# A change to a kernel

A Trainium2 kernel in Tile for eight cores. Each change is traced through the code before it is run; then its result is given, and at the end why.

## The inputs

From the reference program:

~~~python
D_MODEL = 1024
BATCH = 1
SEQ = 1024
DEPTH = 1
CHUNK = 128
SG_HEADS = 8
SG_WIDTH = D_MODEL
SG_HEAD_DIM = SG_WIDTH // SG_HEADS
CV_WIDTH = D_MODEL
CV_K = 31
FFN_DIM = 2816
FFN_K = 3
EPS = 1e-6
IN_COLS = 2 * SG_WIDTH + 2 * CV_WIDTH + 2 * D_MODEL
kernel_name = "hybrid_gmlp_conformer_convffn_encoder"
_drawn_inputs = setup_float32
def setup_float32(seed: int = 0) -> dict:
    key = jax.random.key(0)
    ks = jax.random.split(key, 20)
    f32 = jnp.float32
    L, D = DEPTH, D_MODEL
    def nrm(k, shape, scale):
        return jax.random.normal(k, shape, f32) * scale
    return {
        "x": jax.random.normal(ks[0], (BATCH, SEQ, D), f32),
        "norm1_g": 1.0 + nrm(ks[1], (L, D), 0.02),
        "w_in": nrm(ks[2], (L, D, IN_COLS), D ** -0.5),
        "sg_ln_g": 1.0 + nrm(ks[3], (L, SG_WIDTH), 0.02),
        "sg_ln_b": nrm(ks[4], (L, SG_WIDTH), 0.02),
        "sg_w": nrm(ks[5], (L, SG_HEADS, CHUNK, CHUNK), CHUNK ** -0.5),
        "sg_b": 1.0 + nrm(ks[6], (L, SG_HEADS, CHUNK), 0.1),
        "w_a_out": nrm(ks[7], (L, SG_WIDTH, D), SG_WIDTH ** -0.5),
        "cv_dw_w": nrm(ks[8], (L, CV_K, CV_WIDTH), CV_K ** -0.5),
        "cv_dw_b": nrm(ks[9], (L, CV_WIDTH), 0.02),
        "cv_ln_g": 1.0 + nrm(ks[10], (L, CV_WIDTH), 0.02),
        "cv_ln_b": nrm(ks[11], (L, CV_WIDTH), 0.02),
        "w_b_out": nrm(ks[12], (L, CV_WIDTH, D), CV_WIDTH ** -0.5),
        "w_o": nrm(ks[13], (L, D, D), D ** -0.5),
        "norm2_g": 1.0 + nrm(ks[14], (L, D), 0.02),
        "w_up": nrm(ks[15], (L, D, 2 * FFN_DIM), D ** -0.5),
        "ffn_dw_w": nrm(ks[16], (L, FFN_K, FFN_DIM), FFN_K ** -0.5),
        "ffn_dw_b": nrm(ks[17], (L, FFN_DIM), 0.02),
        "w_down": nrm(ks[18], (L, FFN_DIM, D), FFN_DIM ** -0.5),
        "final_g": 1.0 + nrm(ks[19], (D,), 0.02),
    }
def setup_float32(seed=0):
    import zlib
    import numpy as np
    out = dict(_drawn_inputs(seed))
    spreads = {}
    factors = {'norm1_g': 3.482,
     'sg_ln_g': 8.0,
     'sg_ln_b': 8.0,
     'cv_dw_b': 18.937,
     'cv_ln_g': 62.352,
     'cv_ln_b': 64.0,
     'norm2_g': 12.288,
     'ffn_dw_b': 16.894,
     'final_g': 8.047,
     'sg_b': 3.819}
    for name, (base, spread) in spreads.items():
        noise = np.random.default_rng([zlib.crc32(name.encode()), seed]).standard_normal(out[name].shape)
        drawn = base * np.exp(spread * noise) if base else spread * noise
        out[name] = __import__('jax').numpy.asarray(drawn.astype(out[name].dtype))
    for name, factor in factors.items():
        out[name] = (out[name] * factor).astype(out[name].dtype)
    return out
def setup_inputs():
    return {k: jnp.asarray(v).astype(jnp.bfloat16) for k, v in setup_float32(0).items()}
~~~

## The kernel

This version passes the check below. Lines that stand in the diff are not repeated here, as marked.

~~~python
from contextlib import ExitStack
import concourse.bass as bass
import concourse.tile as tile
from concourse import mybir
from concourse.masks import make_identity
BF = mybir.dt.bfloat16
F32 = mybir.dt.float32
ACT = mybir.ActivationFunctionType
OP = mybir.AluOpType
ALL = ("core_a", "core_b", "hbm")
GROUPS = [list(range(8))]
P = 128
EPS = 1e-6
MB = [128, 128, 96]
def input_shard_spec():
    return {
        "cv_dw_w": (None, None, ALL),
        "cv_dw_b": (None, ALL),
        "ffn_dw_w": (None, None, ALL),
        "ffn_dw_b": (None, ALL),
        "x": (None, ALL, None),
    }
def kernel(tc: tile.TileContext, ins: dict, outs: list) -> None:
    nc = tc.nc
    out = outs[0]
    V, A, G, PE, SP = nc.vector, nc.scalar, nc.gpsimd, nc.tensor, nc.sync
    pid = SP.partition_id()
    with ExitStack() as ctx:
# ... lines 29 to 36 stand in the diff
            return ov.tile(list(shape), dt, name=name, offset=int(kb * 1024))
# ... lines 38 to 71 stand in the diff
        SP.dma_start(out=sgw[:], in_=ins["sg_w"][0].rearrange("h i j -> i h j"))
        sgb = T([1, 1024], BF, "sgb")
        SP.dma_start(out=sgb[:], in_=ins["sg_b"][0].rearrange("h i -> (h i)").unsqueeze(0))
        gB, bB = O([P, 1024], BF, "gB", 22.5), O([P, 1024], BF, "bB", 24.5)
        SP.dma_start(out=gB[:], in_=ins["sg_ln_g"].broadcast_to([P, 1024]))
        SP.dma_start(out=bB[:], in_=ins["sg_ln_b"].broadcast_to([P, 1024]))
        cg, cb, g2 = (T([P, 8], BF, n) for n in ("cg", "cb", "g2"))
        for t, n in ((cg, "cv_ln_g"), (cb, "cv_ln_b"), (g2, "norm2_g")):
            SP.dma_start(out=t[:], in_=ins[n][0].rearrange("(k p) -> p k", p=P))
        wa, wb, wo = (T([P, 8, 1024], BF, n) for n in ("wa", "wb", "wo"))
        def load_rows(w, name):
            v = ins[name][0].rearrange("(r p) c -> p r c", p=P)
# ... lines 84 to 157 stand in the diff
                s = sems.pop()
                n = cc.remote_dma_broadcast_einops(dst, src, remote_sem=s, **kw)
                cc.wait_inc(s, n, acquire=[dst])
            def a2a(dst, src):
                send(dst, src, rearrange="R p S f -> S p R f")
            def ag(dst, src):
                send(dst, src, repeat="R p f -> S p R f")
            def rstd(ssq, n):
                t = rot.tile([P, 1], F32, name="rs_t")
                if n == 2:
                    G.tensor_scalar(t[:], ssq[:, 0:1], ssq[:, 1:2], EPS, OP.add, OP.add)
                else:
                    G.tensor_scalar(t[:], ssq[:, 0:1], EPS, None, OP.add)
# ... lines 171 to 210 stand in the diff
                    PE.matmul(
                        pm[:].rearrange("p (r t) -> p r t", r=4),
                        win_ag[:, k, gi, :],
                        nr[:, t * 4 : (t + 1) * 4, k, :],
# ... lines 215 to 235 stand in the diff
                    PE.matmul(pm[:], nr[:, c, k, :], w[:, k, :], start=(k == 0), stop=(k == 7))
# ... lines 237 to 243 stand in the diff
                pc = MM()
                for i in range(8):
                    for b in range(4):
                        PE.matmul(
                            pc[32 * b : 32 * b + 32, :],
                            cw[:, b * 8 + i, :],
                            X[:, b, i + t * 512 : i + t * 512 + 512],
                            start=(i == 0),
                            stop=(i == 7),
                            tile_position=(0, 32 * b),
                        )
                sl = slice(t * 4, t * 4 + 4)
                pv = pc[:].rearrange("p (s t) -> p s t", s=4)
                A.activation(csend[:, sl, :], pv, ACT.Identity, bias=cvb[:, 0:1])
# ... lines 258 to 265 stand in the diff
                PE.matmul(pstat[:, s, 1:2], csq[:, s, :], ones[:, 0:1], start=True, stop=True)
# ... lines 267 to 277 stand in the diff
                V.bn_stats(st[:, i, :], vr[:, 1024 + i * 512 : 1536 + i * 512])
            V.bn_aggr(mv[:], st[:])
            rv = rstd(mv[:, 1:2], 1)
            vn = T([P, 1024], BF, "vn")
# ... lines 282 to 287 stand in the diff
                for j in range(4):
                    h = i * 4 + j
                    o = pm[:, j * P : (j + 1) * P]
# ... lines 291 to 323 stand in the diff
            V.tensor_tensor(sm[:, 2:3], sm[:, 0:1], sm[:, 0:1], OP.mult)
# ... lines 325 to 339 stand in the diff
                V.tensor_tensor(cn[:, sl, :], cn[:, sl, :], rb[:, 1:2, :].to_broadcast([P, 4, P]), OP.subtract)
                for r in range(q * 4, q * 4 + 4):
                    A.activation(ct[:, r, :], cn[:, r, :], ACT.Tanh, bias=cbh[:, r : r + 1], scale=cgh[:, r : r + 1])
                    V.tensor_scalar(cy[:, r, :], cn[:, r, :], cgh[:, r : r + 1], cbh[:, r : r + 1], OP.mult, OP.add)
                for r in range(q * 4, q * 4 + 4, 2):
# ... lines 345 to 428 stand in the diff
                for i in range(2):
                    for r in range(8):
                        PE.matmul(
                            py[i][:],
                            arecv[b][:m, r, :],
                            wd[b][:m, r, i * 512 : (i + 1) * 512],
                            start=(b == 0 and r == 0),
                            stop=(b == 2 and r == 7),
                        )
# ... lines 438 to 450 stand in the diff
~~~

## The check

Each version is built for the chip and then run in the instruction-level simulator with its race detector on. The run must end, and the outputs must be finite and agree with the reference within bounds. A version can fail by a data race, a semaphore race, a deadlock, NaN or inf, wrong values, a read of memory that it has not written, or a refusal by the build. The simulator fills memory that was never written with NaN and refuses most reads of bytes that still belong to an earlier tile. Tile gives a tile its slot at its first write; tiles of one tag take their slots in the order in which the code first writes them, while other ready work may be reordered; a deadlock over slots is found when the kernel is built.

## Change 1, to the kernel above

~~~diff
--- before.py
+++ after.py
@@ -29,8 +29,8 @@
         sb = ctx.enter_context(tc.sbuf_pool(name="sb", bufs=1))
         ov = ctx.enter_context(tc.sbuf_pool(name="ov", bufs=1))
         rot = ctx.enter_context(tc.sbuf_pool(name="rot", bufs=2))
-        ps = ctx.enter_context(tc.psum_pool(name="ps", bufs=7))
-        pst = ctx.enter_context(tc.psum_pool(name="pst", bufs=1))
+        ps = ctx.enter_context(tc.psum_pool(name="ps", bufs=6))
+        pst = ctx.enter_context(tc.psum_pool(name="pst", bufs=2))
         def T(shape, dt, name):
             return sb.tile(list(shape), dt, name=name)
         def O(shape, dt, name, kb):
@@ -38,34 +38,37 @@
         def MM(shape=(P, 512)):
             return ps.tile(list(shape), F32, tag="mm", name="mm")
         def TP():
-            return pst.tile([P, 8, P], BF, tag="tp", name="tp")
+            return pst.tile([P, 4, P], BF, tag="tp", name="tp")
         nrecv = T([P, 8, 1024], BF, "nrecv")
         uvrecv = T([P, 8, 256], BF, "uvrecv")
         grecv = T([P, 8, 256], BF, "grecv")
         crecv = T([P, 8, P], BF, "crecv")
         srecv = T([P, 8, 2], F32, "srecv")
+        r1c = T([P, 8, 1], F32, "r1c")
+        rrow = [T([1, 8, 2, P], BF, f"rrow{i}") for i in range(2)]
         arecv = [T([P, 8, P], BF, f"arecv{b}") for b in range(3)]
-        recvs = [nrecv, uvrecv, grecv, crecv, srecv, *arecv]
+        recvs = [nrecv, uvrecv, grecv, crecv, srecv, r1c, *rrow, *arecv]
         w_in = ins["w_in"]
         xo = T([P, 1024], BF, "xo")
         for i in range(2):
             SP.dma_start(out=xo[:, i * 512 : (i + 1) * 512], in_=ins["x"][0, :, i * 512 : (i + 1) * 512])
         g1 = T([P, 8], BF, "g1")
-        A.dma_start(out=g1[:], in_=ins["norm1_g"][0].rearrange("(k p) -> p k", p=P))
+        SP.dma_start(out=g1[:], in_=ins["norm1_g"][0].rearrange("(k p) -> p k", p=P))
         win_ag = O([P, 8, 2, P], BF, "win_ag", 0)
         win_uv = O([P, 8, 256], BF, "win_uv", 4)
         win_gg = O([P, 8, 256], BF, "win_gg", 8)
         def wslice(c0, n, k0, k1):
             return w_in[0, k0 * P : k1 * P, bass.ds(pid * n + c0, n)].rearrange("(k p) c -> p k c", p=P)
-        for gi, c0 in ((1, 3072), (0, 2048)):
-            SP.dma_start(out=win_ag[:, :, gi, :], in_=wslice(c0, 128, 0, 8))
         for k0 in (0, 4):
-            SP.dma_start(out=win_uv[:, k0 : k0 + 4, :], in_=wslice(0, 256, k0, k0 + 4))
+            for gi, c0 in ((1, 3072), (0, 2048)):
+                SP.dma_start(out=win_ag[:, k0 : k0 + 4, gi, :], in_=wslice(c0, 128, k0, k0 + 4))
         taps = T([32, P], BF, "taps")
         G.memset(taps[:], 0.0)
         SP.dma_start(out=taps[0:31, :], in_=ins["cv_dw_w"][0])
         cvb = T([P, 1], BF, "cvb")
         SP.dma_start(out=cvb[:], in_=ins["cv_dw_b"].rearrange("o c -> c o"))
+        for k0 in (0, 4):
+            SP.dma_start(out=win_uv[:, k0 : k0 + 4, :], in_=wslice(0, 256, k0, k0 + 4))
         for k0 in (0, 4):
             SP.dma_start(out=win_gg[:, k0 : k0 + 4, :], in_=wslice(4096, 256, k0, k0 + 4))
         sgw = O([P, 8, P], BF, "sgw", 20.5)
@@ -84,74 +87,28 @@
             for r in range(8):
                 SP.dma_start(out=w[:, r, :], in_=v[:, r, :])
         load_rows(wa, "w_a_out")
-        load_rows(wb, "w_b_out")
-        load_rows(wo, "w_o")
-        wup = T([P, 8, 704], BF, "wup")
-        for k0 in range(0, 8, 2):
-            for i in range(2):
-                SP.dma_start(
-                    out=wup[:, k0 : k0 + 2, i * 352 : (i + 1) * 352],
-                    in_=ins["w_up"][0, k0 * P : (k0 + 2) * P, bass.ds(pid * 352 + i * 2816, 352)].rearrange(
-                        "(k p) c -> p k c", p=P
-                    ),
-                )
-        fw, fb = T([P, 3, 3], BF, "fw"), T([P, 3], BF, "fb")
-        for b in range(3):
-            m = MB[b]
-            SP.dma_start(out=fw[:m, b, :], in_=ins["ffn_dw_w"][0, :, b * P : b * P + m].rearrange("k c -> c k"))
-            SP.dma_start(out=fb[:m, b : b + 1], in_=ins["ffn_dw_b"][:, b * P : b * P + m].rearrange("o c -> c o"))
-        fg = T([P, 1024], BF, "fg")
-        SP.dma_start(out=fg[:], in_=ins["final_g"][:].unsqueeze(0).broadcast_to([P, 1024]))
-        wd = [T([P, 8, 1024], BF, "wd0"), wa, None]
-        wdv = ins["w_down"][0].rearrange("(r f) c -> f r c", r=8)
-        def load_wd(b):
-            for r in range(8):
-                SP.dma_start(out=wd[b][: MB[b], r, :], in_=wdv[b * P : b * P + MB[b], r, :])
-        load_wd(0)
+        warm = T([P, 512], BF, "warm")
+        V.memset(warm[:], 0.0)
+        wact = T([P, 1], F32, "wact")
+        V.memset(wact[:], 0.0)
+        A.activation(wact[:], wact[:], ACT.Gelu_apprx_tanh)
         ident = T([P, P], BF, "ident")
         make_identity(nc, ident[:])
+        mhalf = T([P, 1], F32, "mhalf")
+        G.memset(mhalf[:], -0.5)
+        ones = T([P, P], BF, "ones")
+        G.memset(ones[:], 1.0)
         identf = T([P, P], F32, "identf")
         V.tensor_copy(identf[:], ident[:])
-        ones = T([P, P], BF, "ones")
-        G.memset(ones[:], 1.0)
-        onesf = T([P, P], F32, "onesf")
-        G.memset(onesf[:], 1.0)
         hT = O([P, 1056], BF, "hT", 26.5)
         G.memset(hT[:, 0:15], 0.0)
         G.memset(hT[:, 1039:1056], 0.0)
-        e4 = T([P, 32], BF, "e4")
-        for j in range(4):
-            V.tensor_copy(e4[32 * j : 32 * j + 32, :], ident[32 * j : 32 * j + 32, 32 * j : 32 * j + 32])
-        wsc = MM((P, 4, 8))
-        for b in range(4):
-            for j in range(4):
-                PE.matmul(
-                    wsc[32 * j : 32 * j + 32, b, :],
-                    taps[:, 32 * b : 32 * b + 32],
-                    ident[0:32, 8 * j : 8 * j + 8],
-                    start=True,
-                    stop=True,
-                    tile_position=(0, 32 * j),
-                )
-        cw = T([P, 32, 32], BF, "cw")
-        V.scalar_tensor_tensor(
-            cw[:],
-            e4[:].unsqueeze(1).to_broadcast([P, 32, 32]),
-            0.5,
-            wsc[:].rearrange("p b i -> p (b i)").unsqueeze(2).to_broadcast([P, 32, 32]),
-            OP.mult,
-            OP.mult,
-        )
-        g1f, g2f = T([P, 8], F32, "g1f"), T([P, 8], F32, "g2f")
-        V.tensor_copy(g1f[:], g1[:])
-        G.tensor_copy(g2f[:], g2[:])
-        cgh, cbh = T([P, 8], F32, "cgh"), T([P, 8], F32, "cbh")
-        V.tensor_scalar(cgh[:], cg[:], 0.5, None, OP.mult)
-        V.tensor_scalar(cbh[:], cb[:], 0.5, None, OP.mult)
-        mhalf = T([P, 1], F32, "mhalf")
-        G.memset(mhalf[:], -0.5)
+        def warmup(n):
+            pm = MM()
+            for _ in range(n):
+                PE.matmul(pm[:], warm[:, 0:P], warm[:], start=True, stop=True)
         NAG = 4
-        nsems = 2 * NAG + 4 + 3 + 2
+        nsems = 2 * NAG + 3 + 4 + 3 + 2
         with tc.collective(replica_groups=GROUPS, shared_outs=[t[:] for t in recvs], sems=nsems) as cc:
             sems = list(cc.sems)
             def send(dst, src, **kw):
@@ -171,40 +128,83 @@
                 r = rot.tile([P, 1], F32, name="rs_r")
                 G.tensor_tensor(r[:], t[:], mhalf[:], OP.pow)
                 return r
-            def sumsq(src, dst, eng):
-                if eng is A:
-                    junk = rot.tile([P, 512], BF, name="junk")
-                    A.activation(junk[:], src, ACT.Square, scale=1.0 / 32, accum_out=dst)
-                else:
-                    junk = rot.tile([P, 512], BF, name="junkv")
-                    V.scalar_tensor_tensor(junk[:], src, 1.0 / 1024, src, OP.mult, OP.mult, accum_out=dst)
-            def norm_T_ag(src, ssq, g, nn, nsend):
-                r = rstd(ssq, 2)
-                V.tensor_scalar(nn[:, 0:512], src[:, 0:512], r[:], None, OP.mult)
-                A.activation(nn[:, 512:1024], src[:, 512:1024], ACT.Copy, scale=r[:])
+            def sumsq(src, dst):
+                junk = rot.tile([P, 512], BF, name="junk")
+                A.activation(junk[:], src, ACT.Square, scale=1.0 / 32, accum_out=dst)
+            nsend = T([P, 8, P], BF, "nsend")
+            nfl = nsend[:].rearrange("p a b -> p (a b)")
+            def transposes(src, h):
                 tp = TP()
-                for k in range(8):
-                    PE.transpose(tp[:, k, :], nn[:, k * P : (k + 1) * P], ident[:])
-                for q in range(NAG):
-                    for k in range(q * 8 // NAG, (q + 1) * 8 // NAG):
-                        if k % 2 == 0:
-                            V.tensor_scalar(nsend[:, k, :], tp[:, k, :], g[:, k : k + 1], None, OP.mult)
-                        else:
-                            A.activation(nsend[:, k, :], tp[:, k, :], ACT.Copy, scale=g[:, k : k + 1])
-                    sl = slice(q * 1024 // NAG, (q + 1) * 1024 // NAG)
-                    ag(nrecv[:, :, sl], nsend[:].rearrange("p a b -> p (a b)")[:, sl])
+                for k in range(4):
+                    PE.transpose(tp[:, k, :], src[:, (h * 4 + k) * P : (h * 4 + k + 1) * P], ident[:])
+                return tp
+            def send_T(src, g, h):
+                tp = transposes(src, h)
+                n = NAG // 2
+                w = 4 // n
+                for q in range(n):
+                    k0 = h * 4 + q * w
+                    V.tensor_tensor(
+                        nsend[:, k0 : k0 + w, :],
+                        tp[:, q * w : (q + 1) * w, :],
+                        g[:, k0 : k0 + w].unsqueeze(2).to_broadcast([P, w, P]),
+                        OP.mult,
+                    )
+                    sl = slice(k0 * P, (k0 + w) * P)
+                    ag(nrecv[:, :, sl], nfl[:, sl])
+            def send_row(r, dst):
+                pr = MM((1, P))
+                PE.matmul(pr[:], r[:], identf[:], start=True, stop=True)
+                rs = rot.tile([1, 2, P], BF, name="rs_row")
+                V.tensor_copy(rs[:, 0, :], pr[:])
+                V.tensor_tensor(rs[:, 1, :], pr[:], rs[:, 0, :], OP.subtract)
+                ag(dst[:].rearrange("o r a t -> o r (a t)"), rs[:].rearrange("o a t -> o (a t)"))
+            Rb = T([P, 1024], F32, "Rb")
+            def bcast_row(row):
+                for t in range(2):
+                    pr = MM()
+                    for a in range(2):
+                        PE.matmul(
+                            pr[:].rearrange("p (r t) -> p r t", r=4),
+                            ones[0:1, :],
+                            row[:, t * 4 : (t + 1) * 4, a, :],
+                            start=(a == 0),
+                            stop=(a == 1),
+                        )
+                    A.copy(Rb[:, t * 512 : (t + 1) * 512], pr[:])
             nr = nrecv[:].rearrange("p r (k t) -> p r k t", k=8)
+            warmup(6)
+            for h in range(2):
+                send_T(xo, g1, h)
             ss1 = T([P, 2], F32, "ss1")
-            sumsq(xo[:, 0:512], ss1[:, 0:1], V)
-            sumsq(xo[:, 512:1024], ss1[:, 1:2], A)
-            nn = T([P, 1024], BF, "nn")
-            nsend = T([P, 8, P], BF, "nsend")
-            norm_T_ag(xo, ss1, g1f, nn, nsend)
-            wsT = O([P, 8, P], BF, "wsT", 28.75)
-            tp = TP()
-            for h in range(8):
-                PE.transpose(tp[:, h, :], sgw[:, h, :], ident[:])
-            V.tensor_copy(wsT[:], tp[:])
+            for i in range(2):
+                sumsq(xo[:, i * 512 : (i + 1) * 512], ss1[:, i : i + 1])
+            r1 = rstd(ss1, 2)
+            send_row(r1, rrow[0])
+            ag(r1c[:], r1[:])
+            wsc = MM((P, 4, 8))
+            for b in range(4):
+                for j in range(4):
+                    PE.matmul(
+                        wsc[32 * j : 32 * j + 32, b, :],
+                        taps[:, 32 * b : 32 * b + 32],
+                        ident[0:32, 8 * j : 8 * j + 8],
+                        start=True,
+                        stop=True,
+                        tile_position=(0, 32 * j),
+                    )
+            e4 = T([P, 32], BF, "e4")
+            for j in range(4):
+                G.tensor_copy(e4[32 * j : 32 * j + 32, :], ident[32 * j : 32 * j + 32, 32 * j : 32 * j + 32])
+            cw = T([P, 32, 32], BF, "cw")
+            V.scalar_tensor_tensor(
+                cw[:],
+                e4[:].unsqueeze(1).to_broadcast([P, 32, 32]),
+                0.5,
+                wsc[:].rearrange("p b i -> p (b i)").unsqueeze(2).to_broadcast([P, 32, 32]),
+                OP.mult,
+                OP.mult,
+            )
             acc = {(gi, t): MM() for t in range(2) for gi in (1, 0)}
             for k in range(8):
                 for (gi, t), pm in acc.items():
@@ -215,21 +215,62 @@
                         start=(k == 0),
                         stop=(k == 7),
                     )
+                if k == 3:
+                    bcast_row(rrow[0])
             X = O([P, 4, 1032], BF, "X", 12)
             for t in range(2):
+                sl = slice(t * 512, (t + 1) * 512)
+                gr = rot.tile([P, 512], F32, name="gr")
+                V.tensor_tensor(gr[:], acc[1, t][:], Rb[:, sl], OP.mult)
+                ar = rot.tile([P, 512], F32, name="ar")
+                V.tensor_tensor(ar[:], acc[0, t][:], Rb[:, sl], OP.mult)
                 tg = rot.tile([P, 512], BF, name="tg")
-                A.activation(tg[:], acc[1, t][:], ACT.Tanh, scale=0.5)
+                A.activation(tg[:], gr[:], ACT.Tanh, scale=0.5)
                 V.scalar_tensor_tensor(
-                    hT[:, 15 + t * 512 : 15 + (t + 1) * 512], tg[:], 1.0, acc[0, t][:], OP.add, OP.mult
+                    hT[:, 15 + t * 512 : 15 + (t + 1) * 512], tg[:], 1.0, ar[:], OP.add, OP.mult
                 )
-            hv = hT[:]
             for j in range(4):
                 for b in range(4):
-                    eng = G if (j + b) % 2 else A
-                    eng.dma_start(
+                    SP.dma_start(
                         out=X[32 * j : 32 * j + 32, b, 0:1031],
                         in_=hT[32 * b : 32 * b + 32, 8 * j : 8 * j + 1031],
                     )
+            load_rows(wb, "w_b_out")
+            load_rows(wo, "w_o")
+            wup = T([P, 8, 704], BF, "wup")
+            for k0 in range(0, 8, 2):
+                for i in range(2):
+                    SP.dma_start(
+                        out=wup[:, k0 : k0 + 2, i * 352 : (i + 1) * 352],
+                        in_=ins["w_up"][0, k0 * P : (k0 + 2) * P, bass.ds(pid * 352 + i * 2816, 352)].rearrange(
+                            "(k p) c -> p k c", p=P
+                        ),
+                    )
+            fw, fb = T([P, 3, 3], BF, "fw"), T([P, 3], BF, "fb")
+            for b in range(3):
+                m = MB[b]
+                SP.dma_start(out=fw[:m, b, :], in_=ins["ffn_dw_w"][0, :, b * P : b * P + m].rearrange("k c -> c k"))
+                SP.dma_start(out=fb[:m, b : b + 1], in_=ins["ffn_dw_b"][:, b * P : b * P + m].rearrange("o c -> c o"))
+            fg = T([P, 1024], BF, "fg")
+            SP.dma_start(out=fg[:], in_=ins["final_g"][:].unsqueeze(0).broadcast_to([P, 1024]))
+            wd = [T([P, 8, 1024], BF, "wd0"), wa, None]
+            wdv = ins["w_down"][0].rearrange("(r f) c -> f r c", r=8)
+            def load_wd(b):
+                for r in range(8):
+                    SP.dma_start(out=wd[b][: MB[b], r, :], in_=wdv[b * P : b * P + MB[b], r, :])
+            load_wd(0)
+            wsT = O([P, 8, P], BF, "wsT", 28.75)
+            for h in range(2):
+                tp = TP()
+                for k in range(4):
+                    PE.transpose(tp[:, k, :], sgw[:, h * 4 + k, :], ident[:])
+                V.tensor_copy(wsT[:, h * 4 : h * 4 + 4, :], tp[:])
+            fwf, fbf = T([P, 3, 3], F32, "fwf"), T([P, 3], F32, "fbf")
+            cgh, cbh = T([P, 8], F32, "cgh"), T([P, 8], F32, "cbh")
+            V.tensor_scalar(cgh[:], cg[:], 0.5, None, OP.mult)
+            V.tensor_scalar(cbh[:], cb[:], 0.5, None, OP.mult)
+            r1h = T([P, 8], F32, "r1h")
+            V.tensor_scalar(r1h[:], r1c[:, :, 0], 0.5, None, OP.mult)
             def natural(w, c):
                 pm = MM((P, 256))
                 for k in range(8):
@@ -237,7 +278,7 @@
                 return pm
             uvsend = O([P, 8, 256], BF, "uvsend", 30.75)
             for c in range(8):
-                A.activation(uvsend[:, c, :], natural(win_uv, c)[:], ACT.Gelu_apprx_tanh)
+                A.activation(uvsend[:, c, :], natural(win_uv, c)[:], ACT.Gelu_apprx_tanh, scale=r1c[:, c, :])
             a2a(uvrecv[:], uvsend[:])
             csend, csq = T([P, 8, P], BF, "csend"), T([P, 8, P], BF, "csq")
             for t in range(2):
@@ -258,8 +299,9 @@
                 V.tensor_tensor(csq[:, sl, :], csend[:, sl, :], csend[:, sl, :], OP.mult)
             a2a(crecv[:], csend[:])
             gsend = T([P, 8, 256], BF, "gsend")
-            for c in range(4):
-                A.activation(gsend[:, c, :], natural(win_gg, c)[:], ACT.Tanh, scale=0.5)
+            def gate(c):
+                A.activation(gsend[:, c, :], natural(win_gg, c)[:], ACT.Tanh, scale=r1h[:, c : c + 1])
+            gate(0)
             pstat = MM((P, 8, 2))
             for s in range(8):
                 PE.matmul(pstat[:, s, 0:1], csend[:, s, :], ones[:, 0:1], start=True, stop=True)
@@ -267,11 +309,9 @@
             ssend = T([P, 8, 2], F32, "ssend")
             V.tensor_copy(ssend[:], pstat[:])
             a2a(srecv[:], ssend[:])
-            for c in range(4, 8):
-                A.activation(gsend[:, c, :], natural(win_gg, c)[:], ACT.Tanh, scale=0.5)
-            a2a(grecv[:], gsend[:])
-            wd[2] = O([P, 8, 1024], BF, "wd2", 0)
-            load_wd(2)
+            gate(1)
+            gate(2)
+            gate(3)
             st, mv = T([P, 2, 6], F32, "st"), T([P, 2], F32, "mv")
             vr = uvrecv[:].rearrange("p a b -> p (a b)")
             for i in range(2):
@@ -282,6 +322,8 @@
             V.tensor_scalar(vn[:], vr[:, 1024:2048], mv[:, 0:1], rv[:], OP.subtract, OP.mult)
             V.tensor_tensor(vn[:], vn[:], gB[:], OP.mult)
             V.tensor_tensor(vn[:], vn[:], bB[:], OP.add)
+            gate(4)
+            gate(5)
             sgu = T([P, 1024], BF, "sgu")
             for i in range(2):
                 pm = MM()
@@ -291,33 +333,6 @@
                     PE.matmul(o, wsT[:, h, :], vn[:, h * P : (h + 1) * P], start=True, stop=False)
                     PE.matmul(o, sgb[:, h * P : (h + 1) * P], ones[0:1, :], start=False, stop=True)
                 V.tensor_tensor(sgu[:, i * 512 : (i + 1) * 512], vr[:, i * 512 : (i + 1) * 512], pm[:], OP.mult)
-            def transpose8(src, dst):
-                tp = TP()
-                for r in range(8):
-                    PE.transpose(tp[:, r, :], src[:, r * P : (r + 1) * P], ident[:])
-                V.tensor_copy(dst[:, 0:4, :], tp[:, 0:4, :])
-                A.copy(dst[:, 4:8, :], tp[:, 4:8, :])
-            sguT = T([P, 8, P], BF, "sguT")
-            transpose8(sgu, sguT)
-            def rowmm(lhs, w):
-                res = []
-                for i in range(2):
-                    pm = MM()
-                    for r in range(8):
-                        PE.matmul(pm[:], lhs[:, r, :], w[:, r, i * 512 : (i + 1) * 512], start=(r == 0), stop=(r == 7))
-                    res.append(pm)
-                return res
-            m1 = O([P, 1024], F32, "m1", 20.5)
-            for i, pm in enumerate(rowmm(sguT, wa)):
-                V.scalar_tensor_tensor(
-                    m1[:, i * 512 : (i + 1) * 512].rearrange("p (r c) -> p r c", r=2),
-                    grecv[:, i * 2 : (i + 1) * 2, :],
-                    1.0,
-                    pm[:].rearrange("p (r c) -> p r c", r=2),
-                    OP.add,
-                    OP.mult,
-                )
-            load_wd(1)
             tot, sm = T([P, 2], F32, "tot"), T([P, 4], F32, "sm")
             V.tensor_reduce(tot[:], srecv[:].rearrange("p r f -> p f r"), mybir.AxisListType.X, OP.add)
             V.tensor_scalar(sm[:, 0:2], tot[:], 1.0 / 1024, None, OP.mult)
@@ -325,15 +340,46 @@
             V.tensor_tensor(sm[:, 3:4], sm[:, 1:2], sm[:, 2:3], OP.subtract)
             V.tensor_scalar(sm[:, 3:4], sm[:, 3:4], 0.0, None, OP.max)
             rc = rstd(sm[:, 3:4], 1)
+            gate(6)
+            gate(7)
+            a2a(grecv[:], gsend[:])
+            wd[2] = O([P, 8, 1024], BF, "wd2", 0)
+            load_wd(2)
+            def evac(tp, dst, h, eng=V):
+                if eng is A:
+                    A.copy(dst[:, h * 4 : h * 4 + 4, :], tp[:])
+                else:
+                    V.tensor_copy(dst[:, h * 4 : h * 4 + 4, :], tp[:])
+            sguT = T([P, 8, P], BF, "sguT")
+            for h in range(2):
+                evac(transposes(sgu, h), sguT, h, A)
             dgs = T([P, 2, P], F32, "dgs")
             V.tensor_scalar(dgs[:, 0, :], identf[:], rc[:], None, OP.mult)
             V.tensor_scalar(dgs[:, 1, :], dgs[:, 0, :], sm[:, 0:1], None, OP.mult)
+            onesf = T([P, P], F32, "onesf")
+            G.memset(onesf[:], 1.0)
             pb = MM((P, 2, P))
             PE.matmul(pb[:], onesf[:], dgs[:], start=True, stop=True)
             rb = T([P, 2, P], BF, "rb")
             V.tensor_copy(rb[:], pb[:])
+            def rowmm(lhs, w, i):
+                pm = MM()
+                for r in range(8):
+                    PE.matmul(pm[:], lhs[:, r, :], w[:, r, i * 512 : (i + 1) * 512], start=(r == 0), stop=(r == 7))
+                return pm
+            def gated(pm, i, first, dst):
+                V.scalar_tensor_tensor(
+                    dst.rearrange("p (r c) -> p r c", r=2),
+                    grecv[:, first + i * 2 : first + (i + 1) * 2, :],
+                    1.0,
+                    pm[:].rearrange("p (r c) -> p r c", r=2),
+                    OP.add,
+                    OP.mult,
+                )
+            pya = [rowmm(sguT, wa, i) for i in range(2)]
+            load_wd(1)
             cn, ct, cy = (O([P, 8, P], BF, n, kb) for n, kb in (("cn", 26.5), ("ct", 28.75), ("cy", 30.75)))
-            sT = T([P, 8, P], BF, "sT")
+            sT = csq
             for q in range(2):
                 sl = slice(q * 4, q * 4 + 4)
                 V.tensor_tensor(cn[:, sl, :], crecv[:, sl, :], rb[:, 0:1, :].to_broadcast([P, 4, P]), OP.mult)
@@ -345,84 +391,103 @@
                     V.scalar_tensor_tensor(
                         sT[:, r : r + 2, :], ct[:, r : r + 2, :], 1.0, cy[:, r : r + 2, :], OP.add, OP.mult
                     )
-            pms = [MM(), MM()]
-            for r in range(8):
-                for i in range(2):
+            m1 = O([P, 1024], F32, "m1", 20.5)
+            mg = vn
+            mT = sguT
+            for i in range(2):
+                gated(pya[i], i, 0, m1[:, i * 512 : (i + 1) * 512])
+            pyb = [rowmm(sT, wb, i) for i in range(2)]
+            pho = [MM(), MM()]
+            def wo_mm(i, h):
+                for r in range(h * 4, h * 4 + 4):
                     PE.matmul(
-                        pms[i][:], sT[:, r, :], wb[:, r, i * 512 : (i + 1) * 512], start=(r == 0), stop=(r == 7)
-                    )
-            mg = T([P, 1024], BF, "mg")
-            for i, pm in enumerate(pms):
+                        pho[i][:], mT[:, r, :], wo[:, r, i * 512 : (i + 1) * 512], start=(r == 0), stop=(r == 7)
+                    )
+            for i in range(2):
                 sl = slice(i * 512, (i + 1) * 512)
                 m2 = rot.tile([P, 512], F32, name="m2")
-                V.scalar_tensor_tensor(
-                    m2[:].rearrange("p (r c) -> p r c", r=2),
-                    grecv[:, 4 + i * 2 : 6 + i * 2, :],
-                    1.0,
-                    pm[:].rearrange("p (r c) -> p r c", r=2),
-                    OP.add,
+                gated(pyb[i], i, 4, m2[:])
+                V.tensor_tensor(mg[:, sl], m2[:], m1[:, sl], OP.add)
+                evac(transposes(mg, i), mT, i, A)
+                if i == 0:
+                    wo_mm(0, 0)
+                    wo_mm(1, 0)
+            hh = O([P, 1024], F32, "hh", 26.5)
+            hb = T([P, 1024], BF, "hb")
+            ss2 = T([P, 2], F32, "ss2")
+            wo_mm(0, 1)
+            wo_mm(1, 1)
+            for i in range(2):
+                sl = slice(i * 512, (i + 1) * 512)
+                V.scalar_tensor_tensor(hb[:, sl], pho[i][:], 0.5, xo[:, sl], OP.mult, OP.add)
+                send_T(hb, g2, i)
+                V.scalar_tensor_tensor(hh[:, sl], pho[i][:], 0.5, xo[:, sl], OP.mult, OP.add)
+                sumsq(hh[:, sl], ss2[:, i : i + 1])
+            r2 = rstd(ss2, 2)
+            r2k = T([P, 1], F32, "r2k")
+            G.tensor_copy(r2k[:], r2[:])
+            send_row(r2k, rrow[1])
+            V.tensor_copy(fwf[:], fw[:])
+            V.tensor_copy(fbf[:], fb[:])
+            def up(accs, c0, ks, hook=None):
+                for k in ks:
+                    for (b, t), pm in accs.items():
+                        m = MB[b]
+                        PE.matmul(
+                            pm[:m].rearrange("p (r t) -> p r t", r=4),
+                            wup[:, k, c0 + b * P : c0 + b * P + m],
+                            nr[:, t * 4 : (t + 1) * 4, k, :],
+                            start=(k == 0),
+                            stop=(k == 7),
+                        )
+            gT = [O([P, 1026], BF, f"gT{b}", 34.75 + 2.25 * b) for b in range(3)]
+            for b in range(3):
+                G.memset(gT[b][:, 0:1], 0.0)
+                G.memset(gT[b][:, 1025:1026], 0.0)
+            def gate_out(accs):
+                for (b, t), pm in accs.items():
+                    m = MB[b]
+                    sl = slice(t * 512, (t + 1) * 512)
+                    V.tensor_tensor(gT[b][:m, 1 + t * 512 : 1 + (t + 1) * 512], pm[:m], Rb[:m, sl], OP.mult)
+            g01 = {(b, t): MM() for b in range(2) for t in range(2)}
+            up(g01, 0, range(0, 6))
+            bcast_row(rrow[1])
+            up(g01, 0, range(6, 8))
+            gate_out(g01)
+            asends = [rot.tile([P, 8, P], BF, name="asend", bufs=3) for b in range(3)]
+            def conv_val(b, t):
+                m = MB[b]
+                o = t * 512
+                ac = rot.tile([P, 512], F32, name="ac")
+                A.activation(
+                    ac[:m],
+                    gT[b][:m, 1 + o : 513 + o],
+                    ACT.Identity,
+                    bias=fbf[:m, b : b + 1],
+                    scale=fwf[:m, b, 1:2],
+                )
+                V.scalar_tensor_tensor(ac[:m], gT[b][:m, o : 512 + o], fwf[:m, b, 0:1], ac[:m], OP.mult, OP.add)
+                V.scalar_tensor_tensor(ac[:m], gT[b][:m, 2 + o : 514 + o], fwf[:m, b, 2:3], ac[:m], OP.mult, OP.add)
+                ge = rot.tile([P, 512], BF, name="ge")
+                A.activation(ge[:m], ac[:m], ACT.Gelu_apprx_tanh)
+                pv = {(b, t): MM()}
+                up(pv, 352, range(8))
+                V.tensor_tensor(
+                    asends[b][:m, t * 4 : (t + 1) * 4, :],
+                    ge[:m].rearrange("p (s t) -> p s t", s=4),
+                    pv[b, t][:m].rearrange("p (s t) -> p s t", s=4),
                     OP.mult,
                 )
-                V.tensor_tensor(mg[:, sl], m2[:], m1[:, sl], OP.add)
-            mT = sguT
-            transpose8(mg, mT)
-            hh = O([P, 1024], F32, "hh", 26.5)
-            ss2 = T([P, 2], F32, "ss2")
-            for i, pm in enumerate(rowmm(mT, wo)):
-                sl = slice(i * 512, (i + 1) * 512)
-                V.scalar_tensor_tensor(hh[:, sl], pm[:], 0.5, xo[:, sl], OP.mult, OP.add)
-                sumsq(hh[:, sl], ss2[:, i : i + 1], A if i == 0 else V)
-            norm_T_ag(hh, ss2, g2f, nn, nsend)
-            def upmm(c0, m, t):
-                pm = MM()
-                for k in range(8):
-                    PE.matmul(
-                        pm[:m].rearrange("p (r t) -> p r t", r=4),
-                        wup[:, k, c0 : c0 + m],
-                        nr[:, t * 4 : (t + 1) * 4, k, :],
-                        start=(k == 0),
-                        stop=(k == 7),
-                    )
-                return pm
-            gacc = {(b, t): MM() for b in range(3) for t in range(2)}
-            for k in range(8):
-                for (b, t), pm in gacc.items():
-                    m = MB[b]
-                    PE.matmul(
-                        pm[:m].rearrange("p (r t) -> p r t", r=4),
-                        wup[:, k, b * P : b * P + m],
-                        nr[:, t * 4 : (t + 1) * 4, k, :],
-                        start=(k == 0),
-                        stop=(k == 7),
-                    )
-            gT = [O([P, 1026], BF, f"gT{b}", 34.75 + 2.25 * b) for b in range(3)]
-            for b in range(3):
-                m = MB[b]
-                G.memset(gT[b][:, 0:1], 0.0)
-                G.memset(gT[b][:, 1025:1026], 0.0)
+            conv_val(0, 0)
+            conv_val(0, 1)
+            a2a(arecv[0][:], asends[0][:])
+            g2t = {(2, t): MM() for t in range(2)}
+            up(g2t, 0, range(8))
+            gate_out(g2t)
+            for b in (1, 2):
                 for t in range(2):
-                    A.copy(gT[b][:m, 1 + t * 512 : 1 + (t + 1) * 512], gacc[b, t][:m])
-            for b in range(3):
-                m = MB[b]
-                asend = rot.tile([P, 8, P], BF, name="asend", bufs=3)
-                for t in range(2):
-                    ac = rot.tile([P, 512], F32, name="ac")
-                    o = t * 512
-                    V.tensor_scalar(
-                        ac[:m], gT[b][:m, 1 + o : 513 + o], fw[:m, b, 1:2], fb[:m, b : b + 1], OP.mult, OP.add
-                    )
-                    V.scalar_tensor_tensor(ac[:m], gT[b][:m, o : 512 + o], fw[:m, b, 0:1], ac[:m], OP.mult, OP.add)
-                    V.scalar_tensor_tensor(ac[:m], gT[b][:m, 2 + o : 514 + o], fw[:m, b, 2:3], ac[:m], OP.mult, OP.add)
-                    ge = rot.tile([P, 512], BF, name="ge")
-                    A.activation(ge[:m], ac[:m], ACT.Gelu_apprx_tanh)
-                    pv = upmm(352 + b * P, m, t)
-                    V.tensor_tensor(
-                        asend[:m, t * 4 : (t + 1) * 4, :],
-                        ge[:m].rearrange("p (s t) -> p s t", s=4),
-                        pv[:m].rearrange("p (s t) -> p s t", s=4),
-                        OP.mult,
-                    )
-                a2a(arecv[b][:m], asend[:m])
+                    conv_val(b, t)
+                a2a(arecv[b][: MB[b]], asends[b][: MB[b]])
             py = [MM(), MM()]
             for b in range(3):
                 m = MB[b]
@@ -438,13 +503,11 @@
             ss3 = T([P, 2], F32, "ss3")
             for i in range(2):
                 sl = slice(i * 512, (i + 1) * 512)
-                V.tensor_tensor(hh[:, sl], py[i][:], hh[:, sl], OP.add)
-                sumsq(hh[:, sl], ss3[:, i : i + 1], A if i == 0 else V)
+                V.scalar_tensor_tensor(hh[:, sl], py[i][:], r2k[:], hh[:, sl], OP.mult, OP.add)
+                sumsq(hh[:, sl], ss3[:, i : i + 1])
             r3 = rstd(ss3, 2)
-            osend = nsend
-            of = osend[:].rearrange("p a b -> p (a b)")
             for i in range(2):
                 sl = slice(i * 512, (i + 1) * 512)
-                V.scalar_tensor_tensor(of[:, sl], hh[:, sl], r3[:], fg[:, sl], OP.mult, OP.mult)
-                ag(nrecv[:, :, sl], of[:, sl])
+                V.scalar_tensor_tensor(nfl[:, sl], hh[:, sl], r3[:], fg[:, sl], OP.mult, OP.mult)
+                ag(nrecv[:, :, sl], nfl[:, sl])
                 SP.dma_start(out=out[0, :, sl].rearrange("(r p) d -> p r d", p=P), in_=nrecv[:, :, sl])
~~~

### Trace

**Step 1. Hunks in order.**
- Pools: `ps` goes from 7 to 6 slots and `pst` from 1 to 2. `TP()` becomes [P,4,P] BF.
- Receivers: `r1c` and two `rrow` join `recvs`. Loads move to SP, and `win_ag` splits by k0.
- Removed: `nn`, `g1f`, `g2f`, `junkv`, `mg`, `sT`, `transpose8`. Added: `warm`, `wact`. The loads of wb, wo, wup, fw, fb, fg and wd0 move after X.
- `nsems` becomes `2*NAG+3+4+3+2`. x is sent unnormalised, and row and column scales are sent separately.
- `gr`, `ar` and `Rb` apply the scale. uv and gates use `r1c`/`r1h`.
- Gates are interleaved; `sT = csq`, `mg = vn`, `mT = sguT`.
- `hb`, `r2k`, `fwf`, `fbf`, `up`, `gate_out` and `conv_val` are new. The tail uses `r2k`.

**Step 2. Do the PSUM slots suffice?** 6 + 2 banks make 8. A TP tile is 4·128·2 = 1024 bytes, inside one bank. The mm order is warmup (1), pr (2), wsc (3), acc (4 to 7), then two bcast tiles (8, 9). Tile 7 takes the slot of tile 1, which PE alone uses. Tiles 8 and 9 take the slots of pr and wsc, read by `rs` and `cw`. The four acc tiles plus two fill exactly six. Later `pya` 2, `pyb` 2 and `pho` 2 are six, with `pb` read before. Then g01 4 plus 2 bcast tiles are six, freed by `gate_out(g01)` and `A.copy(Rb...)` before the first `pv`. No cycle appears.

**Step 3. Accumulation bits.** Does any interleaving clear a group? `acc`, `pho` and `g01` members hold whole banks each. In `bcast_row` a=0 starts and a=1 stops in its own bank. The Trainium skill's PSUM page gives the bank by quadrant as the cleared region, and no two open groups share one.

**Step 4. Semaphore count.** `nsems` = 8+3+4+3+2 = 20. Pops: `send_T` sends 2 per half, so 4 for x and 4 for hb; two `send_row` and one `r1c` make 3; uv, c, s, g make 4; arecv 3; final 2. Total 20, one each.

**Step 5. Can a peer overwrite `nrecv` while it is read?** The hb send needs `pho`, thus `grecv`, `crecv` and `uvrecv` from every peer. Those need all acc, uv and gg matmuls of that peer, the readers of `nr`. The final `ag` needs all three `arecv`, which need every `up` of each peer, through `gate_out` and `pv`. `rrow[0]`, `rrow[1]` and `r1c` are each received once. The order holds.

**Step 6. Arithmetic of the scale.** `pr` is [1,128] = r.T @ identity. `rs` holds its high and low bf16 parts; `bcast_row` adds both over [1,4,128] pieces into [P,512], so column r·128+t carries the scale of that token. acc uses the same `(r t)` order. `natural(w, c)` puts tokens on partitions, and `scale=r1c[:, c, :]` is [P,1]. `r1h` halves it for the tanh. `py·r2k + hh` scales the FFN, whose value half had no scale, while the gate half gets `Rb`. The residual is right.

**Step 7. Operands.** `V.tensor_tensor(rs[:, 1, :], pr[:], rs[:, 0, :], ...)` has one PSUM input. `send_T` has tp in PSUM and g in SBUF. `gr` and `ar` have one PSUM input each. G touches no PSUM: `e4` and `r2k` copy SBUF.

**Step 8. Overlays and aliases.** `csq` is last read by `pstat` before `sT`; `vn` is last read by the sgu matmuls before `mg`; `sguT` is read by `pya` before `mT`. `m1` at 20.5 to 24.5 covers sgw and gB, read earlier. `hh` at 26.5 to 30.5 covers cn and ct, written after `sT`. `wd2` at 0 to 16 covers the win tiles and X, after `gate(7)` and the convolution. Tile tracks these accesses.

**Step 9. Space, in bytes per partition.** Receivers: 16384+4096+4096+2048+64+32+8192+6144 = 41056. xo to wo: 53570. warm to identf: 2056. nsend, Rb, ss1, e4, cw: 8264. wup, fw, fb, fg, wd0: 29720. Small floats: 144. csend to rb: 16528. hb, ss2, r2k, ss3: 2068. Sum 153406. rot: 16+2048+1024+8192+2048+4096+4096+2048+6144 = 29712. ov ends at 34.75+4.5+2.004 KiB, about 42244. Total about 225362, or 220.1 KiB. The active partition is 229376; the SBUF page puts about 208 KiB usable after a descriptor scratch. The version before sums to about 204.0 KiB. This exceeds 208 KiB but not 224 KiB; whether this build reserves the scratch is not printed. A refusal is possible, not settled.

**Step 10. Who writes what the new copies read?** The loads are `SP.dma_start(out=fw[:m, b, :], ...)` and `out=fb[:m, b : b + 1]` with m = MB[b]. Trip b=0 writes partitions 0 to 127 of column block 0; b=1 does the same for block 1; b=2 has m=96, so it writes partitions 0 to 95 of block 2. No memset of `fw` or `fb` is printed, and both tiles are created just before the loop, all within the diff.

The new readers are `V.tensor_copy(fwf[:], fw[:])` and `V.tensor_copy(fbf[:], fb[:])`. They read all 128 partitions of all blocks, so they read `fw[96:128, 2, :]` (32 partitions, 3 values each) and `fb[96:128, 2:3]`. Nothing wrote those bytes. The code before read `fw[:m, b, 1:2]` and `fb[:m, b : b + 1]`, never beyond m.

Does the garbage reach an output? `conv_val` uses `fwf[:m, ...]` with m=96 for b=2, so it stops there. The read itself still touches memory holding the NaN fill, and the check names a read of unwritten memory as a failure. The copy runs on every schedule and every core.

**Step 11. Remaining reads.** `gT` edges are memset on all partitions; `gate_out` writes `[:m]` and `conv_val` reads `[:m]`. `a2a(arecv[b][: MB[b]], asends[b][: MB[b]])` sends only written rows. X column 1031 is not read, since the conv ends at 7+512+512 = 1031 exclusive. hT is covered: 0 to 15 and 1039 to 1056 by memset, the rest by two pieces.

**Step 12. Weighing.** Slots, semaphores, cross-core order and arithmetic close. Two matters stay open. Space depends on an unprinted reserve. The full-tile copies of `fw` and `fb` certainly read 32 partitions that no DMA fills. If the build accepts the size, the simulator should meet that read first; the NaN it carries goes no further than unused rows, so values would otherwise agree. The forecast is a read of unwritten memory.

Verdict before the run: it reads memory that it has not written, or goes out of bounds (chance of passing: 33 in 100).

### Result

The version was refused by the build.

~~~text
ValueError: Not enough space for pool "rot" with 29.125 kb per partition, max_allocated=0 in MemoryType.SB. There was 16.34375 kb per partition left
Pool allocated at kernel.py:38
~~~

## Trying a fix

Step 9 left the size open. The message says that "rot" needs 29.125 kb where 16.34375 kb is left, 12.78125 kb too little. With each `rs_t` and `rs_r` tile padded to 32 bytes, the names sum so: 64 + 64 + 2048 (`junk`) + 1024 (`rs_row`) + 16384 (`gr`, `ar`, `m2`, `ac`) + 4096 (`tg`, `ge`) + 6144 (`asend`) = 29824 bytes. The change added `gr` and `ar` here, and tiles such as `Rb`, `warm` and `hb` to `sb`. A repair must free 13088 bytes. The four F32 temporaries are short-lived, so one tag of two slots saves 12288; one tag for `tg` and `ge` saves 2048. Step 10's copies of `fw` and `fb` read unwritten partitions 96 to 127 of block 2, so they are cut to `MB[b]`.

~~~diff
--- before.py
+++ after.py
@@ -221,9 +221,9 @@
             for t in range(2):
                 sl = slice(t * 512, (t + 1) * 512)
-                gr = rot.tile([P, 512], F32, name="gr")
+                gr = rot.tile([P, 512], F32, tag="wide", name="gr")
                 V.tensor_tensor(gr[:], acc[1, t][:], Rb[:, sl], OP.mult)
-                ar = rot.tile([P, 512], F32, name="ar")
+                ar = rot.tile([P, 512], F32, tag="wide", name="ar")
                 V.tensor_tensor(ar[:], acc[0, t][:], Rb[:, sl], OP.mult)
-                tg = rot.tile([P, 512], BF, name="tg")
+                tg = rot.tile([P, 512], BF, tag="half", name="tg")
                 A.activation(tg[:], gr[:], ACT.Tanh, scale=0.5)
                 V.scalar_tensor_tensor(
@@ -406,5 +406,5 @@
             for i in range(2):
                 sl = slice(i * 512, (i + 1) * 512)
-                m2 = rot.tile([P, 512], F32, name="m2")
+                m2 = rot.tile([P, 512], F32, tag="wide", name="m2")
                 gated(pyb[i], i, 4, m2[:])
                 V.tensor_tensor(mg[:, sl], m2[:], m1[:, sl], OP.add)
@@ -428,6 +428,8 @@
             G.tensor_copy(r2k[:], r2[:])
             send_row(r2k, rrow[1])
-            V.tensor_copy(fwf[:], fw[:])
-            V.tensor_copy(fbf[:], fb[:])
+            for b in range(3):
+                m = MB[b]
+                V.tensor_copy(fwf[:m, b, :], fw[:m, b, :])
+                V.tensor_copy(fbf[:m, b : b + 1], fb[:m, b : b + 1])
             def up(accs, c0, ks, hook=None):
                 for k in ks:
@@ -459,5 +461,5 @@
                 m = MB[b]
                 o = t * 512
-                ac = rot.tile([P, 512], F32, name="ac")
+                ac = rot.tile([P, 512], F32, tag="wide", name="ac")
                 A.activation(
                     ac[:m],
@@ -469,5 +471,5 @@
                 V.scalar_tensor_tensor(ac[:m], gT[b][:m, o : 512 + o], fwf[:m, b, 0:1], ac[:m], OP.mult, OP.add)
                 V.scalar_tensor_tensor(ac[:m], gT[b][:m, 2 + o : 514 + o], fwf[:m, b, 2:3], ac[:m], OP.mult, OP.add)
-                ge = rot.tile([P, 512], BF, name="ge")
+                ge = rot.tile([P, 512], BF, tag="half", name="ge")
                 A.activation(ge[:m], ac[:m], ACT.Gelu_apprx_tanh)
                 pv = {(b, t): MM()}
~~~

"rot" falls by 14336 bytes to 15488, or 15.125 kb, under the 16.34375 kb left. Each trip writes `gr` and `ar` and frees both before the next needs them; `m2` and `ac` follow one at a time, so two slots bring no cycle. The copies now read only loaded rows. What remains is what the refusal hid: the one-partition sends of `rs_row`, the reordered slots of `mm`, and the rounding of the unnormalised rows. Chance of passing: 77 in 100.

The patched version passed the check.

The run confirms that the two shared tags in `rot` bring the pools within the space and that the build and the simulator accept the result (it was not run on a chip). The patch cures the refusal and keeps all of the change. Two "wide" slots now serve `gr`, `ar`, `m2` and `ac`, which had two slots each. No run tested the narrowed `fw` and `fb` copies alone, so they are not proven to be needed.

## Why change 1 failed

The limit that decides is the usable part of a partition, not its active 224 KiB: the Trainium skill's SBUF page leaves about 208 KiB after the DMA-descriptor scratch. By step 9's sums for `sb` and `ov` that leaves 17342 bytes for `rot`, close to what the build offered; 224 KiB would have left nearly 33 KiB. The kernel before the change fitted because it took about 204.0 KiB.

On a chip. The build refuses this version, so no program exists and nothing reaches a chip.

The trace in hindsight. Step 9 had the right numbers and left them unresolved. It reached 220.1 KiB, cited 208 KiB usable, then wrote "whether this build reserves the scratch is not printed", although the page states the carveout. The sum stood 12 KiB over the page's figure, while its total for the passing kernel sat just under it. Its `rot` total of 29712 bytes misses only the 32-byte rounding of `rs_t` and `rs_r`.

Step 12 then ranked an event of a run above one at the build. No read can be met in a program that was never made.

Step 10's second fault, `V.tensor_copy(fwf[:], fw[:])` reading rows 96 to 127 of block 2, agrees with the printed code, but no run showed it. The patched version copies `[:m]` of each block and so does not have it.

To carry over. When a change adds or enlarges SBUF tiles, or gives rotating tiles new names, add up all the SBUF pools that are open together, rounding each tile up to a multiple of 32 bytes, against the roughly 208 KiB the SBUF page calls usable. Treat an overrun as met before any fault of the run.
